# A change to a kernel

A Trainium2 kernel in raw Bass. Each change is traced through the code before it is run; then its result is given, and at the end why.

## The inputs

From the reference program:

~~~python
D_MODEL = 1024
BATCH = 1
SEQ = 256
DEPTH = 2
N_MOD = 6
CONV_CH = 512
CONV_WIDTH = 31
N_HEADS = 8
HEAD_DIM = 64
ATTN_W = N_HEADS * HEAD_DIM
IDX_HEADS = 8
IDX_DIM = 32
TOPK_MAX = 256
Q_BLOCK = 128
ROPE_THETA = 10000.0
INDEX_SCALE = (IDX_DIM ** -0.5) * (IDX_HEADS ** -0.5)
N_BRANCH = 2
N_GROUPS = 4
EXPERTS_PER_GROUP = 8
N_EXPERTS = N_GROUPS * EXPERTS_PER_GROUP
TOP_K_INNER = 2
D_EXPERT = 256
EPS = 1e-6
IN_SIZES = (CONV_CH, CONV_CH, ATTN_W, HEAD_DIM, HEAD_DIM, IDX_HEADS * IDX_DIM, IDX_DIM, IDX_HEADS, N_BRANCH * D_MODEL)
N_IN = 2 * CONV_CH + ATTN_W + 2 * HEAD_DIM + IDX_HEADS * IDX_DIM + IDX_DIM + IDX_HEADS + N_BRANCH * D_MODEL
kernel_name = "hybrid_conformer_dsa_hmoe_adaln"
_drawn_inputs = setup_inputs
def setup_inputs(seed: int = 0) -> dict:
    key = jax.random.key(seed)
    ks = jax.random.split(key, 32)
    f32 = jnp.float32
    def nrm(k, shape, scale):
        return jax.random.normal(k, shape, f32) * scale
    D = D_MODEL
    return {
        "x": nrm(ks[0], (BATCH, SEQ, D), 1.0),
        "c": nrm(ks[1], (BATCH, D), 1.0),
        "w_ada": nrm(ks[2], (DEPTH, D, N_MOD * D), 0.5 * D ** -0.5),
        "b_ada": nrm(ks[3], (DEPTH, N_MOD * D), 0.02),
        "g_norm1": 1.0 + nrm(ks[4], (DEPTH, D), 0.02),
        "w_in": nrm(ks[5], (DEPTH, D, N_IN), D ** -0.5),
        "q_norm_g": 1.0 + nrm(ks[6], (DEPTH, HEAD_DIM), 0.02),
        "k_norm_g": 1.0 + nrm(ks[7], (DEPTH, HEAD_DIM), 0.02),
        "conv_w": nrm(ks[8], (DEPTH, CONV_WIDTH, CONV_CH), CONV_WIDTH ** -0.5),
        "conv_b": nrm(ks[9], (DEPTH, CONV_CH), 0.02),
        "conv_ln_g": 1.0 + nrm(ks[10], (DEPTH, CONV_CH), 0.02),
        "conv_ln_b": nrm(ks[11], (DEPTH, CONV_CH), 0.02),
        "w_conv_out": nrm(ks[12], (DEPTH, CONV_CH, D), CONV_CH ** -0.5),
        "b_conv_out": nrm(ks[13], (DEPTH, D), 0.02),
        "w_attn_out": nrm(ks[14], (DEPTH, ATTN_W, D), ATTN_W ** -0.5),
        "w_out": nrm(ks[15], (DEPTH, D, D), D ** -0.5),
        "g_norm2": 1.0 + nrm(ks[16], (DEPTH, D), 0.02),
        "w_group": nrm(ks[17], (DEPTH, D, N_GROUPS), D ** -0.5),
        "b_group": nrm(ks[18], (DEPTH, N_GROUPS), 0.01),
        "w_router": nrm(ks[19], (DEPTH, D, N_EXPERTS), D ** -0.5),
        "b_router": nrm(ks[20], (DEPTH, N_EXPERTS), 0.01),
        "w_gate": nrm(ks[21], (DEPTH, N_EXPERTS, D, D_EXPERT), D ** -0.5),
        "w_up": nrm(ks[22], (DEPTH, N_EXPERTS, D, D_EXPERT), D ** -0.5),
        "w_down": nrm(ks[23], (DEPTH, N_EXPERTS, D_EXPERT, D), D_EXPERT ** -0.5),
    }
def setup_inputs(seed=0):
    import zlib
    import numpy as np
    out = dict(_drawn_inputs(seed))
    spreads = {}
    factors = {'g_norm1': 5.105,
     'q_norm_g': 8.0,
     'k_norm_g': 8.0,
     'conv_b': 6.818,
     'conv_ln_g': 5.895,
     'conv_ln_b': 8.0,
     'b_conv_out': 8.0,
     'g_norm2': 3.167,
     'b_group': 8.0,
     'b_router': 6.659}
    for name, (base, spread) in spreads.items():
        noise = np.random.default_rng([zlib.crc32(name.encode()), seed]).standard_normal(out[name].shape)
        drawn = base * np.exp(spread * noise) if base else spread * noise
        out[name] = __import__('jax').numpy.asarray(drawn.astype(out[name].dtype))
    for name, factor in factors.items():
        out[name] = (out[name] * factor).astype(out[name].dtype)
    return out
~~~

## The kernel

This version passes the check below. Parts that the changes do not touch are left out, as marked.

~~~python
from collections import namedtuple
from contextlib import ExitStack
import concourse.bass as bass
from concourse import mybir
F32 = mybir.dt.float32
I32 = mybir.dt.int32
ALU = mybir.AluOpType
ACT = mybir.ActivationFunctionType
AX = mybir.AxisListType
P = 128
D = 1024
DC = D // P
T = 256
TC = T // P
DEPTH = 2
N_MOD = 6
CH = 512
CC = CH // P
TAPS = 31
HEADS = 8
HD = 64
# ... lines 22 to 27 left out
NE = GROUPS * EPG
# ... lines 29 to 33 left out
COL_Q = 2 * CH
COL_K = COL_Q + HEADS * HD
# ... lines 36 to 42 stand in the diff
ITEM = 4096
NITEM = 6
EXP = 6144
# ... lines 46 to 56 left out
ROWS = {}
# ... lines 58 to 60 left out
    ROWS[_name] = (_at, _at + _n)
    _at += _n
N_ROWS = _at
N_TAPROWS = TAPS * CC
# ... lines 65 to 90 stand in the diff
            return ctx.enter_context(nc.sbuf_tensor(name, shape, dt))
        const = sb("const", [P, N_CONST])
        ring = sb("ring", [P, RING])
        xT = sb("xT", [P, DC, T])
        hT = sb("hT", [P, DC, T])
        vec = sb("vec", [P, DEPTH, N_ROWS])
        taps = sb("taps", [P, DEPTH, TAPS, CC])
        silu_c = sb("silu_c", [P, DC])
        mod = sb("mod", [P, DEPTH, N_MOD * DC])
# ... lines 100 to 106 left out
        EX = {}
        def lay(table, names, at=0):
# ... lines 109 to 120 left out
        arena = sb("arena", [P, max(end_mix, end_ex)])
        offs = sb("offs", [1, DEPTH, NBLK, NE], I32)
        flag = sb("flag", [1, DEPTH], I32)
        def mix(name):
            return arena[:, MIX[name][0]:MIX[name][1]]
# ... lines 126 to 132 left out
        turned = mix("turned").rearrange("p (n t) -> p n t", t=T)
        IQT, IKT, KT, QT = 0, 2, 3, 4
        scores = mix("scores").rearrange("p (h s) -> p h s", h=HEADS)
        probsT = mix("probsT").rearrange("p (h t) -> p h t", h=HEADS)
# ... lines 137 to 140 left out
        gates = mix("gates").rearrange("p (b c t) -> p b c t", b=2, c=DC)
# ... lines 142 to 156 left out
        sorted_x = ex("sorted").rearrange("p (c s) -> p c s", c=DC)
# ... lines 158 to 164 stand in the diff
        rt = ex("route")
# ... lines 166 to 183 left out
        stage = arena[0:N_ROWS, EX["sorted"][0]:EX["sorted"][0] + DEPTH * P].rearrange("r (l q) -> r l q", l=DEPTH)
        stage_taps = arena[0:N_TAPROWS, EX["sorted"][0] + 256:EX["sorted"][0] + 512].rearrange(
# ... lines 186 to 190 left out
        ident, ones, before, iota = k("ident"), k("ones"), k("before"), k("iota")
# ... lines 192 to 197 left out
        def row(layer, name):
            return vec[:, layer, ROWS[name][0]:ROWS[name][1]]
# ... lines 200 to 202 left out
        ps = ctx.enter_context(nc.psum_tensor("ps", [P, 8, 512], F32))
        def item_slot(i):
            return ring[:, (i % NITEM) * ITEM:(i % NITEM + 1) * ITEM]
        def expert_gate(slot):
            return ring[:, slot * EXP:slot * EXP + 2048].rearrange("p (c n) -> p c n", c=DC)
        def expert_up(slot):
            return ring[:, slot * EXP + 2048:slot * EXP + 4096].rearrange("p (c n) -> p c n", c=DC)
        def expert_down(slot):
# ... lines 211 to 217 stand in the diff
        EACH_LAYER = dict(
            sq_ready=2, ssq_ready=2, std_ready=2, scaled=2 * DC, h_ready=2 * DC, index_rotated=1, q_rms_ready=1,
# ... lines 220 to 223 left out
            merged_ready=4, out_done=2, pad_zero=1, logits_done=1, group_shifted=1, group_exp=1, gap_ready=1,
# ... lines 225 to 231 stand in the diff
                self.sem, self.base = semaphore, base
            def at(self, n):
                return self.sem, n + self.base if self.base else n
        shared = {name: sem(name) for name in EACH_LAYER}
        Signals = namedtuple("Signals", (*EACH_LAYER, *OWN))
        sig = [Signals(*(Signal(shared[n], l * each) for n, each in EACH_LAYER.items()),
                       *(Signal(sem(f"{n}_{l}"), 0) for n in OWN)) for l in range(DEPTH)]
        item_in = [[sem(f"item_in_{l}_{s}") for s in range(NITEM)] for l in range(DEPTH)]
        expert_in = [[sem(f"expert_in_{l}_{s}") for s in range(NEXP)] for l in range(DEPTH)]
        block = ctx.enter_context(nc.Block())
        @block.sync
        def _(sp):
# ... lines 244 to 264 stand in the diff
                        src = w["w_out"][l, :, item[1] * 512:(item[1] + 1) * 512].rearrange("(c p) n -> p c n", p=P)
                        dst = dst.rearrange("p (c n) -> p c n", c=DC)
                    else:
                        src = w["w_" + item[0]][l].rearrange("(c p) n -> p c n", p=P)
                        dst = dst.rearrange("p (c n) -> p c n", c=4)
                    sp.dma_start(dst, src).then_inc(item_in[l][i % NITEM], 16)
                def load_expert(slot, e):
                    def src(name, pattern, **kw):
                        return w[name][l, bass.ds(e, 1)].rearrange(pattern, **kw)
                    sp.dma_start(expert_gate(slot).rearrange("p c n -> p (c n)"),
                                 src("w_gate", "a (p c) n -> p (a c n)", c=DC)).then_inc(expert_in[l][slot], 16)
                    sp.dma_start(expert_up(slot).rearrange("p c n -> p (c n)"),
                                 src("w_up", "a (p c) n -> p (a c n)", c=DC)).then_inc(expert_in[l][slot], 16)
# ... lines 278 to 286 stand in the diff
                        sp.wait_ge(*s.expert_used.at((r - 1) * NEXP + slot + 1))
                        load_expert(slot, r * NEXP + slot)
            for t in range(TC):
                sp.wait_ge(y_kept, 2 * t + 2)
                sp.dma_start(out[0, t * P:(t + 1) * P, :], y_nat[:, t, :]).then_inc(y_out, 16)
            sp.wait_ge(y_out, 16 * TC)
        @block.tensor
        def _(pe):
            mm = nc.tensor.matmul
# ... lines 296 to 302 stand in the diff
            last.then_inc(vec_turned, 1)
            pe.wait_ge(x_in, 16)
# ... lines 305 to 307 left out
                                x_nat[:, t, c * P:(c + 1) * P])
# ... lines 309 to 354 stand in the diff
                    return last
# ... lines 356 to 363 left out
                def attention_unit(t, half):
                    n = (t + 1) * P
                    for h in (range(HEADS) if t == 0 else range(4 * half, 4 * half + 4)):
                        q = slice(HD * (h % 2), HD * (h % 2 + 1))
                        at = h // 2 if t == 0 else h // 2 % 2
                        last = mm(ps[:, 4 + h % 2, at * n:(at + 1) * n],
# ... lines 370 to 384 stand in the diff
                for g, group in enumerate(groups):
                    if g == 3:
                        pe.wait_ge(*s.turn_kept.at(1))
                    for half, (kind, n) in enumerate(group):
                        for t in range(TC):
                            src = ir[:, t, 4 * n:4 * n + 4, :] if kind == "i" else qr[:, t, 2 * n:2 * n + 2, :]
                            o = half * T + t * P
                            last = turn(ps[:, 4 + g % 3, o:o + P], src.rearrange("p h d -> p (h d)"))
# ... lines 393 to 414 stand in the diff
                        last = turn(ps[:, 6 + g, i * P:(i + 1) * P], scores0[:, 4 * g + i, :])
# ... lines 416 to 432 left out
                for h in range(HEADS):
                    for sc in range(TC):
# ... lines 435 to 442 stand in the diff
                        last = turn(ps[:, 6 + c // 2, (c % 2) * T + t * P:(c % 2) * T + (t + 1) * P],
# ... lines 444 to 450 stand in the diff
                        last = mm(ps[:, n // 2, (n % 2) * T:(n % 2 + 1) * T], wt[:, c, n * P:(n + 1) * P],
# ... lines 452 to 460 left out
                wt = item(4)
# ... lines 462 to 469 left out
                for n in range(DC):
                    if n % 4 == 0:
                        wt = item(DC)
# ... lines 473 to 478 left out
                    if n % 4 == 3:
# ... lines 480 to 487 stand in the diff
                        last = mm(ps[:, 4, t * (GROUPS + NE):(t + 1) * (GROUPS + NE)], hT[:, c, t * P:(t + 1) * P],
                                  w_route[:, l, c, :], start=c == 0, stop=c == DC - 1)
                last.then_inc(s.logits_done.sem, 1)
                for g in range(4):
                    t, half = g // 2, g % 2
# ... lines 493 to 523 left out
                def down(slot, h_block, bank):
# ... lines 525 to 531 stand in the diff
                pe.wait_ge(*s.offs_ready.at(1))
                big = pe.value_load(flag[0:1, l:l + 1], min_val=0, max_val=1)
                with pe.If(big == 0):
                    def step_up(e, r, j):
                        pe.wait_ge(expert_in[l][j % NEXP], (r + j // NEXP) * 48 + 48)
                        pe.wait_ge(*s.xe_ready.at(e + 1))
                        if not isinstance(e, int) or e >= 2:
                            pe.wait_ge(*s.hid_ready.at(e - 1))
                        gate_up(j % NEXP, xe[:, j % 2], j % 2).then_inc(s.gu_done.sem, 1)
                    def step_down(e, j):
# ... lines 542 to 548 stand in the diff
                        step_down(j, j)
# ... lines 550 to 573 left out
                for g in range(8):
                    j, half = g // 2, g % 2
# ... lines 576 to 589 left out
            for g in range(4):
                t, half = g // 2, g % 2
                for i in range(4):
                    last = turn(ps[:, 4 + g, i * P:(i + 1) * P], xT[:, 4 * half + i, t * P:(t + 1) * P])
                last.then_inc(y_turned, 1)
# ... lines 595 to 605 stand in the diff
                pool.dma_start(w_route[:, l, :, 0:GROUPS],
                               w["w_group"][l].rearrange("(c p) n -> p c n", p=P)).then_inc(small_in, 16)
                pool.dma_start(w_route[:, l, :, GROUPS:],
                               w["w_router"][l].rearrange("(c p) n -> p c n", p=P)).then_inc(small_in, 16)
                pool.dma_start(b_route[:, l, 0:GROUPS], w["b_group"][l:l + 1, :].to_broadcast([P, GROUPS])).then_inc(small_in, 16)
                pool.dma_start(b_route[:, l, GROUPS:], w["b_router"][l:l + 1, :].to_broadcast([P, NE])).then_inc(small_in, 16)
            for l in range(DEPTH):
# ... lines 613 to 619 stand in the diff
                pool.wait_ge(*s.sorted_kept.at(DC))
# ... lines 621 to 637 left out
        @block.scalar
# ... lines 639 to 672 stand in the diff
                    activate(sq, xT[:, :, :], ACT.Square).then_inc(s.sq_ready.sem, 1)
                    act.wait_ge(*s.ssq_ready.at(n))
                    activate(std[:, :], ps[:, 7, 0:T], ACT.Sqrt, bias=eps, scale=1.0 / D).then_inc(s.std_ready.sem, 1)
                    for c in range(DC):
                        act.wait_ge(*s.scaled.at(DC * (n - 1) + c + 1))
# ... lines 678 to 685 stand in the diff
                act.wait_ge(*s.q_rms_ready.at(1))
                activate(rms, sumsq, ACT.Sqrt, bias=eps, scale=1.0 / HD).then_inc(s.q_std_ready.sem, 1)
# ... lines 688 to 707 left out
                keep_index(0)
# ... lines 709 to 723 stand in the diff
                                   ps[:, 6 + g, :].rearrange("p (h t) -> p h t", t=P)).then_inc(s.prob_kept.sem, 1)
                act.wait_ge(*s.pv_done.at(1))
                for g in range(4):
# ... lines 727 to 734 stand in the diff
                activate(ca, cb, ACT.Square).then_inc(s.ln_sq_ready.sem, 1)
                act.wait_ge(*s.var_ready.at(1))
                activate(std[:, :], ps[:, 7, T:2 * T], ACT.Sqrt, bias=eps, scale=1.0 / CH).then_inc(s.ln_std_ready.sem, 1)
# ... lines 738 to 755 left out
                starts = offs[0:1, l].rearrange("q b e -> q (b e)")
# ... lines 757 to 763 stand in the diff
                        act.wait_ge(*s.gu_done.at(e + 1))
                        if not isinstance(e, int) or e >= 2:
                            act.wait_ge(*s.hid_ready.at(e - 1))
                        activate(act_g[:, j % 2, :], ps[:, j % 2, 0:FC * BLK], ACT.Silu).then_inc(s.act_ready.sem, 1)
                    def step_store(e, j):
# ... lines 769 to 775 stand in the diff
                    with act.Fori(1, NE // 2) as r:
# ... lines 777 to 779 left out
# ... lines 780 to 786 stand in the diff
                    def step_slow(e, b):
                        n = e * NBLK + b
                        act.wait_ge(*s.gu_slow.at(n + 2))
                        activate(act_g[:, 0, :], ps[:, 0, 0:FC * BLK], ACT.Silu).then_inc(s.act_slow.sem, 1)
# ... lines 791 to 809 left out
        def _(dve):
            v = nc.vector
            n_step = Place()
            def mark(ins):
                n_step.n += 1
                ins.then_inc(dve_step, 1)
                return n_step.n
            def sync():
                dve.wait_ge(dve_step, n_step.n)
            def do(ins):
                mark(ins)
# ... lines 821 to 843 stand in the diff
                def norm(n):
                    dve.wait_ge(*s.std_ready.at(n))
                    do(v.reciprocal(rstd[:, :], std[:, :]))
# ... lines 847 to 857 stand in the diff
                    x1, x2 = src[:, :, :, 0:half], src[:, :, :, half:2 * half]
                    o1, o2 = dst[:, :, 0:heads, 0:half], dst[:, :, 0:heads, half:2 * half]
# ... lines 860 to 863 left out
                    mark(tt(t2, x1, sn, ALU.mult))
                    sync()
# ... lines 866 to 879 stand in the diff
                do(v.reciprocal(rms, rms))
                do(tt(qk, qk, rms.rearrange("p (t h) -> p t h", t=TC).unsqueeze(3).to_broadcast(
                    [P, TC, HEADS + 1, HD]), ALU.mult))
# ... lines 883 to 888 stand in the diff
# ... lines 889 to 922 left out
                def convolve(a, b):
                    for tap in range(a, b):
                        for c in range(CC):
                            src, wt = pad[:, c, tap:tap + T], taps[:, l, tap, c:c + 1]
# ... lines 927 to 933 left out
                def normalise(t):
# ... lines 935 to 938 left out
                    for u in range(units):
# ... lines 940 to 943 left out
                        if u < units - 1:
                            mark(last)
                    last.then_inc(s.attn_ready.sem, 1)
# ... lines 947 to 958 stand in the diff
# ... lines 959 to 963 left out
                for c in range(CC):
                    dve.wait_ge(dve_step, at_tap[c])
                    src, wt = pad[:, c, TAPS - 1:], taps[:, l, TAPS - 1, c:c + 1]
# ... lines 967 to 974 left out
                stt(out=cb, in0=ps[:, 7, 0:T].unsqueeze(1).to_broadcast([P, CC, T]), scalar=-1.0 / CH, in1=ca,
                    op0=ALU.mult, op1=ALU.add).then_inc(s.centred.sem, 1)
# ... lines 977 to 999 stand in the diff
                                 scalar=row(l, "b_conv_out")[:, c:c + 1], in1=gates[:, 0, c, :],
                                 op0=ALU.add, op1=ALU.mult))
                    sync()
# ... lines 1003 to 1013 stand in the diff
                        mark(ins)
                    else:
# ... lines 1016 to 1023 stand in the diff
                      b_route[:, l].unsqueeze(1).to_broadcast([P, TC, W]), ALU.add))
# ... lines 1025 to 1156 left out
~~~

## The check

Each version is built for the chip and then run in the instruction-level simulator with its race detector on. The run must end, and the outputs must be finite and agree with the reference within bounds. A version can fail by a data race, a semaphore race, a deadlock, NaN or inf, wrong values, a read of memory that it has not written, or a refusal by the build. The simulator fills memory that was never written with NaN and refuses most reads of bytes that still belong to an earlier tile.

## Change 1, to the kernel above

~~~diff
--- before.py
+++ after.py
@@ -36,7 +36,7 @@
 COL_G = COL_K + 2 * HD + IH * ID + ID + IH
 N_KVI = COL_G - COL_K
 N_IN = COL_G + 2 * D
-BLK = 64
+BLK = 128
 NBLK = T // BLK
 PAIRS = 2 * T
 PADDED = PAIRS + BLK
@@ -65,26 +65,28 @@
 class Place:
     def __init__(self):
         self.item = self.block = self.n = 0
-def mixer_blocks(layer):
-    if layer == 0:
-        return [("M", 0, 0), ("KVI",), ("Q",), ("CA",), ("CB",), ("M", 0, 1), ("G", 0), ("M", 0, 2),
-                ("G", 1), ("M", 1, 0), ("G", 2), ("M", 1, 1), ("M", 1, 2), ("G", 3)]
-    return [("KVI",), ("Q",), ("CA",), ("CB",), ("G", 0), ("G", 1), ("G", 2), ("G", 3)]
+BLOCKS = ("KVI", "Q", "CA", "CB", "G0", "G1", "G2", "G3")
 def mixer_items(layer):
-    items = []
-    for b in mixer_blocks(layer):
-        if b[0] == "M":
-            items += [("ada", b[1], 4 * b[2] + i) for i in range(4)]
-        else:
-            items.append(("in", b))
-    return items + [("attn_out",), ("conv_out",), ("out", 0), ("out", 1)]
-def items_at_block_end(layer):
-    ends, n = [], 0
-    for b in mixer_blocks(layer):
-        n += 4 if b[0] == "M" else 1
-        ends.append(n)
-    return ends
-N_SMALL = DEPTH * (len(ROWS) + 1 + 2 + 2 + 2)
+    def ada(third, l=layer):
+        return [("ada", l, third, i) for i in range(4)]
+    early = ada(1)
+    late = ada(2) + (ada(0, layer + 1) if layer + 1 < DEPTH else [])
+    items = ada(0) if layer == 0 else []
+    items += [("in", "KVI"), early[0], early[1], ("in", "Q"), early[2], ("in", "CA"), early[3]]
+    items += [("in", b) for b in BLOCKS[3:]]
+    items += [("attn_out",), ("conv_out",)] + late[:3] + [("out", 0), ("out", 1)] + late[3:]
+    return items
+def used_by(items):
+    n = {"PE": 0, "DVE": 0}
+    found = []
+    for item in items:
+        who = "DVE" if item[0] == "ada" else "PE"
+        n[who] += 1
+        found.append((who, n[who]))
+    return found
+N_OUT = len(BLOCKS) + 2
+N_STAGE = DEPTH * (len(ROWS) + 1)
+N_SMALL = DEPTH * 6
 def trunk_kernel(nc, w, constants, out):
     with ExitStack() as ctx:
         def sb(name, shape, dt=F32):
@@ -158,7 +160,11 @@
         made = ex("made").rearrange("p (c s) -> p c s", c=DC)
         made_n = arena[:, 0:4 * D].rearrange("p (j d) -> p j d", d=D)
         assert 4 * D <= EX["spread"][0]
-        square2 = made[:, :, 0:T]
+        square2 = mix("gates")[:, 0:DC * T].rearrange("p (c t) -> p c t", c=DC)
+        partial_first = hT[:, :, :].rearrange("p c t -> p (c t)").rearrange("p (i n) -> p i n", i=4)
+        partial_early = mix("gates")[:, DC * T:].rearrange("p (i n) -> p i n", i=4)
+        partial_late = mix("turned").rearrange("p (i n) -> p i n", i=4)
+        partial_next = mix("probsT").rearrange("p (i n) -> p i n", i=4)
         xe = ex("xe").rearrange("p (b c s) -> p b c s", b=2, c=DC)
         act_g = ex("act").rearrange("p (b n) -> p b n", b=2)
         hid = ex("hid").rearrange("p (b f s) -> p b f s", b=2, f=FC)
@@ -211,7 +217,7 @@
             return ring[:, slot * EXP + 4096:slot * EXP + 6144].rearrange("p (f n) -> p f n", f=FC)
         def sem(name):
             return ctx.enter_context(nc.semaphore(name))
-        const_in, x_in, small_in = sem("const_in"), sem("x_in"), sem("small_in")
+        const_in, x_in, stage_in, small_in = sem("const_in"), sem("x_in"), sem("stage_in"), sem("small_in")
         x_turned, vec_turned, vec_kept, silu_c_ready = sem("x_turned"), sem("vec_turned"), sem("vec_kept"), sem("silu_c_ready")
         dve_step = sem("dve_step")
         y_turned, y_kept, y_out = sem("y_turned"), sem("y_kept"), sem("y_out")
@@ -225,7 +231,7 @@
             gap_exp=1, member_ready=1, rank_done=1, hn_turned=4, hn_kept=4, onehot_ready=TC, offs_ready=1,
             sorted_done=DC, sorted_kept=DC, weighted_ready=TC, spread_turned=1, spread_kept=1, tail_zero=1,
             expert_used=NE, experts_done=1, made_turned=8, made_kept=8, final_done=4)
-        OWN = ("item_used", "x_ready", "block_kept", "xe_ready", "gu_done", "act_ready", "hid_ready", "y_stored",
+        OWN = ("item_used", "ada_used", "mod_summed", "x_ready", "block_kept", "xe_ready", "gu_done", "act_ready", "hid_ready", "y_stored",
                "xe_slow", "gu_slow", "act_slow", "hid_slow", "down_slow", "y_slow")
         class Signal:
             def __init__(self, semaphore, base):
@@ -244,21 +250,28 @@
             for l in range(DEPTH):
                 s = sig[l]
                 items = mixer_items(l)
+                users = used_by(items)
+                def wait_used(chosen):
+                    for who, signal in (("PE", s.item_used), ("DVE", s.ada_used)):
+                        counts = [users[i][1] for i in chosen if users[i][0] == who]
+                        if counts:
+                            sp.wait_ge(*signal.at(max(counts)))
                 for i, item in enumerate(items):
                     if i >= NITEM:
-                        sp.wait_ge(*s.item_used.at(i - NITEM + 1))
+                        wait_used([i - NITEM])
                     elif l > 0:
                         last = (i * ITEM + ITEM - 1) // EXP
                         sp.wait_ge(*sig[l - 1].expert_used.at(NE - NEXP + last + 1))
                     dst = item_slot(i)
                     if item[0] == "ada":
-                        _, ml, n = item
+                        _, ml, third, quarter = item
+                        n = 4 * third + quarter
                         src = w["w_ada"][ml, :, n * 512:(n + 1) * 512].rearrange("(c p) n -> p c n", p=P)
                         dst = dst.rearrange("p (c n) -> p c n", c=DC)
                     elif item[0] == "in":
                         b = item[1]
-                        c0, n = {"KVI": (COL_K, N_KVI), "Q": (COL_Q, 512), "CA": (0, 512), "CB": (CH, 512),
-                                 "G": (COL_G + 512 * b[-1] if b[0] == "G" else 0, 512)}[b[0]]
+                        c0, n = {"KVI": (COL_K, N_KVI), "Q": (COL_Q, 512), "CA": (0, 512), "CB": (CH, 512)}.get(
+                            b, (COL_G + 512 * (BLOCKS.index(b) - 4), 512))
                         src = w["w_in"][l, :, c0:c0 + n].rearrange("(c p) n -> p c n", p=P)
                         dst = dst[:, 0:DC * n].rearrange("p (c n) -> p c n", c=DC)
                     elif item[0] == "out":
@@ -278,9 +291,8 @@
                     sp.dma_start(expert_down(slot),
                                  src("w_down", "a (f p) n -> p (a f) n", p=P)).then_inc(expert_in[l][slot], 16)
                 for slot in range(NEXP):
-                    under = [i for i in range(len(items) - NITEM, len(items))
-                             if (i % NITEM) * ITEM < (slot + 1) * EXP and (i % NITEM + 1) * ITEM > slot * EXP]
-                    sp.wait_ge(*s.item_used.at(max(under) + 1))
+                    wait_used([i for i in range(len(items) - NITEM, len(items))
+                               if (i % NITEM) * ITEM < (slot + 1) * EXP and (i % NITEM + 1) * ITEM > slot * EXP])
                     load_expert(slot, slot)
                 with sp.Fori(1, NE // NEXP) as r:
                     for slot in range(NEXP):
@@ -296,7 +308,7 @@
             def turn(dst, src, n_rows=P):
                 return nc.tensor.transpose(dst, src, ident[0:n_rows, 0:n_rows])
             pe.wait_ge(const_in, 16)
-            pe.wait_ge(small_in, 16 * N_SMALL)
+            pe.wait_ge(stage_in, 16 * N_STAGE)
             for l in range(DEPTH):
                 turn(ps[:, 0, l * P:l * P + N_ROWS], stage[:, l, :], N_ROWS)
                 last = turn(ps[:, 0, 256 + l * P:256 + l * P + N_TAPROWS], stage_taps[:, l, :], N_TAPROWS)
@@ -309,46 +321,45 @@
             last.then_inc(x_turned, 1)
             for l in range(DEPTH):
                 s = sig[l]
-                count = Place()
-                def item(c):
-                    i = count.item
+                at = Place()
+                own = [i for i, (who, _) in enumerate(used_by(mixer_items(l))) if who == "PE"]
+                n_ada = 4 if l == 0 else 0
+                def item(c, n=ITEM):
+                    i = own[at.item]
+                    at.item += 1
                     pe.wait_ge(item_in[l][i % NITEM], 16 * (i // NITEM + 1))
-                    count.item += 1
-                    return item_slot(i).rearrange("p (c n) -> p c n", c=c)
-                def run_block(b):
-                    j = count.block
-                    count.block += 1
+                    return item_slot(i)[:, 0:n].rearrange("p (c n) -> p c n", c=c)
+                def run_block():
+                    j = at.block
+                    at.block += 1
                     bank = 2 * (j % 2)
                     if j >= 2:
                         pe.wait_ge(*s.block_kept.at(j - 1))
-                    if b[0] == "M":
-                        for i in range(4):
-                            wt = item(DC)
-                            for n in range(4):
-                                col = 4 * i + n
-                                for c in range(DC):
-                                    last = mm(ps[:, bank, col:col + 1], wt[:, c, n * P:(n + 1) * P],
-                                              silu_c[:, c:c + 1], start=c == 0, stop=c == DC - 1)
-                            last.then_inc(s.item_used.sem, 1)
-                    elif b[0] in ("KVI", "Q"):
-                        n = N_KVI if b[0] == "KVI" else 512
-                        pe.wait_ge(item_in[l][count.item % NITEM], 16 * (count.item // NITEM + 1))
-                        wt = item_slot(count.item)[:, 0:DC * n].rearrange("p (c n) -> p c n", c=DC)
-                        count.item += 1
+                    if BLOCKS[j] in ("KVI", "Q"):
+                        n = N_KVI if BLOCKS[j] == "KVI" else 512
+                        wt = item(DC, DC * n)
                         for t in range(TC):
                             for c in range(DC):
                                 if t == 0:
                                     pe.wait_ge(*s.h_ready.at(c + 1))
                                 last = mm(ps[:, bank + t, 0:n], hT[:, c, t * P:(t + 1) * P], wt[:, c, :],
                                           start=c == 0, stop=c == DC - 1)
-                        last.then_inc(s.item_used.sem, 1)
                     else:
                         wt = item(DC)
                         for n in range(4):
                             for c in range(DC):
                                 last = mm(ps[:, bank + n // 2, (n % 2) * T:(n % 2 + 1) * T],
                                           wt[:, c, n * P:(n + 1) * P], hT[:, c, :], start=c == 0, stop=c == DC - 1)
-                        last.then_inc(s.item_used.sem, 1)
+                    last.then_inc(s.item_used.sem, 1)
+                def sum_modulation(bank, partial, used):
+                    for n in range(4 * 4):
+                        if n % 4 == 0:
+                            pe.wait_ge(*s.ada_used.at(used - 3 + n // 4))
+                        for half in (0, P // 2):
+                            c0 = (n % 4) * P + half
+                            last = mm(ps[half:half + P // 2, bank, n:n + 1], partial[:, n // 4, c0:c0 + P // 2],
+                                      ones[:, 0:1], start=True, stop=True)
+                    last.then_inc(s.mod_summed.sem, 1)
                 def sum_over_channels(dst, src, chunks):
                     for c in range(chunks):
                         last = mm(dst, ones, src[:, c, :], start=c == 0, stop=c == chunks - 1)
@@ -370,15 +381,13 @@
                                   turned[q, QT + h // 2, t * P:(t + 1) * P], turned[q, KT, 0:n],
                                   start=True, stop=True)
                     last.then_inc(s.att_done.sem, 1)
-                blocks = mixer_blocks(l)
-                if blocks[0][0] == "M":
-                    pe.wait_ge(silu_c_ready, 1)
-                    run_block(blocks.pop(0))
+                if l == 0:
+                    sum_modulation(2, partial_first, 4)
                 pe.wait_ge(*s.sq_ready.at(1))
                 sum_over_channels(ps[:, 7, 0:T], square, DC).then_inc(s.ssq_ready.sem, 1)
-                run_block(blocks.pop(0))
-                run_block(blocks.pop(0))
-                run_block(blocks.pop(0))
+                run_block()
+                run_block()
+                run_block()
                 pe.wait_ge(*s.index_rotated.at(1))
                 pe.wait_ge(*s.q_rotated.at(1))
                 groups = ((("i", 0), ("i", 1)), (("i", 2), ("q", 4)), (("q", 0), ("q", 1)), (("q", 2), ("q", 3)))
@@ -393,22 +402,19 @@
                     last.then_inc(s.turn_done.sem, 1)
                 pe.wait_ge(*s.turn_kept.at(4))
                 index_unit(0)
-                run_block(blocks.pop(0))
+                run_block()
                 pe.wait_ge(*s.index_kept.at(1))
                 index_unit(1)
-                run_block(blocks.pop(0))
-                run_block(blocks.pop(0))
+                run_block()
                 pe.wait_ge(*s.index_kept.at(2))
+                sum_modulation(6, partial_early, n_ada + 4)
                 attention_unit(0, 0)
-                if l == 0:
-                    run_block(blocks.pop(0))
                 pe.wait_ge(*s.att_masked.at(1))
                 attention_unit(1, 0)
-                run_block(blocks.pop(0))
+                run_block()
                 pe.wait_ge(*s.att_masked.at(2))
                 attention_unit(1, 1)
-                if l == 0:
-                    run_block(blocks.pop(0))
+                run_block()
                 pe.wait_ge(*s.att_exp.at(8))
                 for g in range(2):
                     for i in range(4):
@@ -435,8 +441,7 @@
                         last = mm(ps[:, 5, h * HD:(h + 1) * HD], probsT[:, h, sc * P:(sc + 1) * P],
                                   kvi[:, sc, HD:2 * HD], start=sc == 0, stop=sc == TC - 1)
                 last.then_inc(s.pv_done.sem, 1)
-                while blocks:
-                    run_block(blocks.pop(0))
+                run_block()
                 pe.wait_ge(*s.attn_ready.at(2))
                 for c in range(4):
                     for t in range(TC):
@@ -444,7 +449,7 @@
                                     attn[:, t, 2 * c:2 * c + 2, :].rearrange("p h d -> p (h d)"))
                 last.then_inc(s.attn_turned.sem, 1)
                 pe.wait_ge(*s.attn_kept.at(1))
-                pe.wait_ge(*s.block_kept.at(count.block))
+                pe.wait_ge(*s.block_kept.at(len(BLOCKS)))
                 wt = item(4)
                 for n in range(DC):
                     for c in range(4):
@@ -480,8 +485,11 @@
                         last.then_inc(s.item_used.sem, 1)
                     elif n % 2:
                         last.then_inc(s.out_done.sem, 1)
+                sum_modulation(4, partial_late, n_ada + 8)
                 pe.wait_ge(*s.sq_ready.at(2))
                 sum_over_channels(ps[:, 7, 0:T], square2, DC).then_inc(s.ssq_ready.sem, 1)
+                if l + 1 < DEPTH:
+                    sum_modulation(5, partial_next, n_ada + 12)
                 pe.wait_ge(*s.h_ready.at(2 * DC))
                 for t in range(TC):
                     for c in range(DC):
@@ -525,7 +533,7 @@
                     wt = expert_down(slot)
                     for c in range(DC):
                         for f in range(FC):
-                            last = mm(ps[:, bank, c * BLK:(c + 1) * BLK], wt[:, f, c * P:(c + 1) * P],
+                            last = mm(ps[:, bank + c // 4, c % 4 * BLK:(c % 4 + 1) * BLK], wt[:, f, c * P:(c + 1) * P],
                                       h_block[:, f, :], start=f == 0, stop=f == FC - 1)
                     return last
                 pe.wait_ge(*s.sorted_kept.at(DC))
@@ -542,7 +550,7 @@
                         pe.wait_ge(*s.hid_ready.at(e + 1))
                         if not isinstance(e, int) or e >= 2:
                             pe.wait_ge(*s.y_stored.at(e - 1))
-                        down(j, hid[:, j % 2], 2 + j % 2).then_inc(s.expert_used.sem, 1)
+                        down(j, hid[:, j % 2], 2 + 2 * (j % 2)).then_inc(s.expert_used.sem, 1)
                     step_up(0, 0, 0)
                     for j in range(NEXP):
                         step_up(j + 1, 0, j + 1)
@@ -595,11 +603,6 @@
         @block.gpsimd
         def _(pool):
             for l in range(DEPTH):
-                for name, (r0, r1) in ROWS.items():
-                    src = w[name][0] if name == "c" else w[name][l]
-                    pool.dma_start(stage[r0:r1, l, :], src.rearrange("(r q) -> r q", q=P)).then_inc(small_in, 16)
-                pool.dma_start(stage_taps[:, l, :],
-                               w["conv_w"][l].rearrange("k (c q) -> (k c) q", q=P)).then_inc(small_in, 16)
                 pool.dma_start(qk_gain[:, l, 0:HEADS, :],
                                w["q_norm_g"][l:l + 1, :].unsqueeze(1).to_broadcast([P, HEADS, HD])).then_inc(small_in, 16)
                 pool.dma_start(qk_gain[:, l, HEADS, :], w["k_norm_g"][l:l + 1, :].to_broadcast([P, HD])).then_inc(small_in, 16)
@@ -613,7 +616,8 @@
                 s = sig[l]
                 pool.wait_ge(*s.x_ready.at(1))
                 pool.memset(pad[:, :, 0:TAPS - 1], 0.0).then_inc(s.pad_zero.sem, 1)
-                pool.wait_ge(*s.x_ready.at(2))
+                pool.wait_ge(*s.ssq_ready.at(2))
+                pool.wait_ge(*s.mod_summed.at(2 + (l == 0) + (l + 1 < DEPTH)))
                 pool.memset(sorted_x[:, :, PAIRS:PADDED], 0.0).then_inc(s.tail_zero.sem, 1)
                 pool.wait_ge(*s.tail_zero.at(1))
                 pool.wait_ge(*s.offs_ready.at(1))
@@ -639,34 +643,37 @@
         def _(act):
             activate = nc.scalar.activation
             act.dma_start(const[:, :], constants).then_inc(const_in, 16)
+            for l in range(DEPTH):
+                for name, (r0, r1) in ROWS.items():
+                    src = w[name][0] if name == "c" else w[name][l]
+                    act.dma_start(stage[r0:r1, l, :], src.rearrange("(r q) -> r q", q=P)).then_inc(stage_in, 16)
+                act.dma_start(stage_taps[:, l, :],
+                              w["conv_w"][l].rearrange("k (c q) -> (k c) q", q=P)).then_inc(stage_in, 16)
             act.dma_start(x_nat, w["x"][0].rearrange("(t p) d -> p t d", p=P)).then_inc(x_in, 16)
             act.wait_ge(vec_kept, 2)
             activate(silu_c[:, :], row(0, "c"), ACT.Silu).then_inc(silu_c_ready, 1)
             for l in range(DEPTH):
                 s = sig[l]
-                blocks = mixer_blocks(l)
-                ends = items_at_block_end(l)
-                count = Place()
+                at = Place()
                 def keep_block():
-                    j = count.block
-                    count.block += 1
-                    b, bank = blocks[j], 2 * (j % 2)
-                    act.wait_ge(*s.item_used.at(ends[j]))
+                    j = at.block
+                    at.block += 1
+                    b, bank = BLOCKS[j], 2 * (j % 2)
+                    act.wait_ge(*s.item_used.at(j + 1))
                     pair = ps[:, bank:bank + 2, :].rearrange("p b (n t) -> p (b n) t", t=T)
-                    if b[0] == "M":
-                        last = nc.scalar.copy(mod[:, b[1], 16 * b[2]:16 * b[2] + 16], ps[:, bank, 0:16])
-                    elif b[0] == "KVI":
+                    if b == "KVI":
                         nc.scalar.copy(qk[:, :, HEADS, :], ps[:, bank:bank + 2, 0:HD])
                         last = nc.scalar.copy(kvi, ps[:, bank:bank + 2, 0:N_KVI])
-                    elif b[0] == "Q":
+                    elif b == "Q":
                         last = nc.scalar.copy(qk[:, :, 0:HEADS, :].rearrange("p t h d -> p t (h d)"),
                                               ps[:, bank:bank + 2, :])
-                    elif b[0] == "CA":
+                    elif b == "CA":
                         last = nc.scalar.copy(ca, pair)
-                    elif b[0] == "CB":
+                    elif b == "CB":
                         last = activate(cb, pair, ACT.Sigmoid)
                     else:
-                        last = activate(gates[:, b[1] // 2, 4 * (b[1] % 2):4 * (b[1] % 2) + 4, :], pair, ACT.Sigmoid)
+                        g = j - 4
+                        last = activate(gates[:, g // 2, 4 * (g % 2):4 * (g % 2) + 4, :], pair, ACT.Sigmoid)
                     last.then_inc(s.block_kept.sem, 1)
                 def norm(n, sq, shift):
                     act.wait_ge(*s.x_ready.at(n))
@@ -678,8 +685,6 @@
                         activate(hT[:, c, :], hT[:, c, :], ACT.Identity,
                                  bias=modulation(l, shift)[:, c:c + 1]).then_inc(s.h_ready.sem, 1)
                 act.wait_ge(const_in, 16)
-                if l == 0:
-                    keep_block()
                 norm(1, square, SHIFT1)
                 keep_block()
                 keep_block()
@@ -709,15 +714,11 @@
                 keep_block()
                 keep_index(1)
                 keep_block()
-                keep_block()
-                if l == 0:
-                    keep_block()
                 exponentials(0)
                 keep_block()
                 exponentials(1)
-                if l == 0:
-                    keep_block()
                 exponentials(2)
+                keep_block()
                 for g in range(2):
                     act.wait_ge(*s.prob_turned.at(g + 1))
                     nc.scalar.copy(probsT[:, 4 * g:4 * g + 4, 0:P],
@@ -727,8 +728,7 @@
                     act.wait_ge(*s.prob_turned.at(2 + g + 1))
                     nc.scalar.copy(probsT[:, 2 * g:2 * g + 2, :],
                                    ps[:, 6 + g % 2, :].rearrange("p (h t) -> p h t", t=T)).then_inc(s.prob_kept.sem, 1)
-                while count.block < len(blocks):
-                    keep_block()
+                keep_block()
                 act.wait_ge(*s.attn_turned.at(1))
                 nc.scalar.copy(attnT, ps[:, 6:8, :].rearrange("p b (n t) -> p (b n) t", t=T)).then_inc(s.attn_kept.sem, 1)
                 act.wait_ge(*s.centred.at(1))
@@ -757,7 +757,7 @@
                 def store(n, bank):
                     at = act.value_load(starts[0:1, bass.ds(n, 1)], min_val=0, max_val=PAIRS)
                     return nc.scalar.copy(made[:, :, bass.ds(at, BLK)],
-                                          ps[:, bank, :].rearrange("p (c s) -> p c s", c=DC))
+                                          ps[:, bank:bank + 2, :].rearrange("p b (c s) -> p (b c) s", s=BLK))
                 with act.If(big == 0):
                     act.preload_act_table(ACT.Silu)
                     def step(e, j):
@@ -769,7 +769,7 @@
                         act.wait_ge(*s.expert_used.at(e + 1))
                         if not isinstance(e, int) or e >= 1:
                             act.wait_ge(*s.y_stored.at(e))
-                        store(e, 2 + j % 2).then_inc(s.y_stored.sem, 1)
+                        store(e, 2 + 2 * (j % 2)).then_inc(s.y_stored.sem, 1)
                     step(0, 0)
                     step(1, 1)
                     step_store(0, 0)
@@ -780,7 +780,7 @@
                         step_store(r * 2, 0)
                     act.wait_ge(*s.expert_used.at(NE))
                     act.wait_ge(*s.y_stored.at(NE - 1))
-                    store(NE - 1, 3).then_inc(s.experts_done.sem, 1)
+                    store(NE - 1, 4).then_inc(s.experts_done.sem, 1)
                 with act.Else():
                     act.preload_act_table(ACT.Silu)
                     act.sem_inc(s.y_slow.sem, 1)
@@ -821,23 +821,32 @@
                 sync()
             tt, ts, stt, red = v.tensor_tensor, v.tensor_scalar, v.scalar_tensor_tensor, v.tensor_reduce
             dve.wait_ge(const_in, 16)
-            dve.wait_ge(small_in, 16 * N_SMALL)
             dve.wait_ge(vec_turned, 1)
             v.tensor_copy(vec[:, :, :], ps[:, 0, 0:256].rearrange("p (l r) -> p l r", l=DEPTH)[:, :, 0:N_ROWS]).then_inc(vec_kept, 1)
             v.tensor_copy(taps[:, :, :, :].rearrange("p l k c -> p l (k c)"),
                           ps[:, 0, 256:512].rearrange("p (l r) -> p l r", l=DEPTH)[:, :, 0:N_TAPROWS]).then_inc(vec_kept, 1)
-            dve.wait_ge(x_turned, 1)
-            v.tensor_copy(xT[:, :, :].rearrange("p c t -> p (c t)"),
-                          ps[:, 4:8, :].rearrange("p b n -> p (b n)")).then_inc(sig[0].x_ready.sem, 1)
             dve.wait_ge(vec_kept, 2)
-            def bias_modulation(ml, a, b):
-                m = mod[:, ml, a:b]
-                return tt(m, m, row(ml, "b_ada")[:, a:b], ALU.add)
             for l in range(DEPTH):
                 s = sig[l]
-                blocks = mixer_blocks(l)
-                ends = items_at_block_end(l)
-                n_items = len(mixer_items(l))
+                users = used_by(mixer_items(l))
+                own = [i for i, (who, _) in enumerate(users) if who == "DVE"]
+                at = Place()
+                def ada_item(partial):
+                    i, n = own[at.item], at.item
+                    at.item += 1
+                    dve.wait_ge(item_in[l][i % NITEM], 16 * (i // NITEM + 1))
+                    wt = item_slot(i).rearrange("p (c n) -> p c n", c=DC)
+                    acc = partial[:, n % 4, :]
+                    do(ts(acc, wt[:, 0, :], silu_c[:, 0:1], None, ALU.mult))
+                    for c in range(1, DC - 1):
+                        do(stt(out=acc, in0=wt[:, c, :], scalar=silu_c[:, c:c + 1], in1=acc,
+                               op0=ALU.mult, op1=ALU.add))
+                    stt(out=acc, in0=wt[:, DC - 1, :], scalar=silu_c[:, DC - 1:DC], in1=acc,
+                        op0=ALU.mult, op1=ALU.add).then_inc(s.ada_used.sem, 1)
+                def keep_modulation(ml, third, bank, nth):
+                    dve.wait_ge(*s.mod_summed.at(nth))
+                    a, b = 16 * third, 16 * third + 16
+                    do(tt(mod[:, ml, a:b], ps[:, bank, 0:16], row(ml, "b_ada")[:, a:b], ALU.add))
                 def gains(n, scale, g):
                     return stt(out=gain[:, l, n, :], in0=modulation(l, scale), scalar=1.0, in1=row(l, g),
                                op0=ALU.add, op1=ALU.mult)
@@ -847,11 +856,23 @@
                     for c in range(DC):
                         stt(out=hT[:, c, :], in0=xT[:, c, :], scalar=gain[:, l, n - 1, c:c + 1], in1=rstd[:, :],
                             op0=ALU.mult, op1=ALU.mult).then_inc(s.scaled.sem, 1)
+                summed = 0
                 if l == 0:
-                    dve.wait_ge(*s.block_kept.at(1))
-                    do(bias_modulation(0, 0, 16))
+                    dve.wait_ge(silu_c_ready, 1)
+                    ada_item(partial_first)
+                    ada_item(partial_first)
+                    dve.wait_ge(x_turned, 1)
+                    v.tensor_copy(xT[:, :, :].rearrange("p c t -> p (c t)"),
+                                  ps[:, 4:8, :].rearrange("p b n -> p (b n)")).then_inc(s.x_ready.sem, 1)
+                    ada_item(partial_first)
+                    ada_item(partial_first)
+                    dve.wait_ge(*s.x_ready.at(1))
+                    summed = 1
+                    keep_modulation(0, 0, 2, summed)
                 do(gains(0, SCALE1, "g_norm1"))
                 norm(1)
+                ada_item(partial_early)
+                ada_item(partial_early)
                 def rotate(dst, src, cos, sin, heads, half):
                     shape = [P, TC, heads, half]
                     cs, sn = cos.unsqueeze(2).to_broadcast(shape), sin.unsqueeze(2).to_broadcast(shape)
@@ -866,14 +887,16 @@
                     mark(tt(o1, o1, t1, ALU.subtract))
                     mark(tt(o2, o2, t2, ALU.add))
                     sync()
-                first = 1 if l == 0 else 0
-                dve.wait_ge(*s.block_kept.at(first + 1))
+                dve.wait_ge(*s.block_kept.at(1))
                 index = kvi[:, :, 2 * HD:2 * HD + (IH + 1) * ID].rearrange("p t (h d) -> p t h d", d=ID)
                 iweight = kvi[:, :, N_KVI - IH:N_KVI]
                 rotate(ir, index, cos_i, sin_i, IH + 1, ID // 2)
                 v.tensor_copy(ir[:, :, IH + 1:IH + 4, :],
                               ir[:, :, IH:IH + 1, :].to_broadcast([P, TC, 3, ID])).then_inc(s.index_rotated.sem, 1)
-                dve.wait_ge(*s.block_kept.at(first + 2))
+                ada_item(partial_early)
+                if l == 0:
+                    dve.wait_ge(small_in, 16 * N_SMALL)
+                dve.wait_ge(*s.block_kept.at(2))
                 do(tt(tmp, qk, qk, ALU.mult))
                 red(sumsq.rearrange("p (t h) -> p t h", t=TC), tmp, AX.X, ALU.add).then_inc(s.q_rms_ready.sem, 1)
                 dve.wait_ge(*s.q_std_ready.at(1))
@@ -883,6 +906,7 @@
                 do(tt(qk, qk, qk_gain[:, l].unsqueeze(1).to_broadcast([P, TC, HEADS + 1, HD]), ALU.mult))
                 rotate(qr, qk, cos_h, sin_h, HEADS + 1, HD // 2)
                 v.tensor_copy(qr[:, :, HEADS + 1, :], qr[:, :, HEADS, :]).then_inc(s.q_rotated.sem, 1)
+                ada_item(partial_early)
                 def add_index(t, heads):
                     n = (t + 1) * P
                     acc = iscore[:, t, 0:n]
@@ -947,12 +971,13 @@
                 dve.wait_ge(*s.index_kept.at(1))
                 add_index(0, range(IH))
                 select(0)
-                dve.wait_ge(*s.block_kept.at(first + 4))
+                dve.wait_ge(*s.block_kept.at(4))
                 dve.wait_ge(*s.pad_zero.at(1))
                 mark(tt(pad[:, :, TAPS - 1:], ca, cb, ALU.mult))
                 dve.wait_ge(*s.index_kept.at(2))
                 add_index(1, range(IH))
                 select(1)
+                keep_modulation(l, 1, 6, summed + 1)
                 mask(0)
                 mask(1)
                 convolve(0, 12)
@@ -977,23 +1002,21 @@
                 dve.wait_ge(*s.ln_std_ready.at(1))
                 do(v.reciprocal(rstd[:, :], std[:, :]))
                 tt(cb, cb, rstd[:, :].unsqueeze(1).to_broadcast([P, CC, T]), ALU.mult).then_inc(s.ln_ready.sem, 1)
-                dve.wait_ge(*s.block_kept.at(len(blocks)))
-                if l == 0:
-                    mark(bias_modulation(0, 16, 48))
-                    mark(bias_modulation(1, 0, 48))
-                    sync()
+                dve.wait_ge(*s.block_kept.at(len(BLOCKS)))
                 for p in range(4):
                     if p < 3:
                         dve.wait_ge(*s.ya_done.at(p + 1))
                     else:
-                        dve.wait_ge(*s.item_used.at(n_items - 3))
+                        dve.wait_ge(*s.item_used.at(N_OUT - 1))
                     g = gates[:, 1, 2 * p:2 * p + 2, :]
                     tt(g, ps[:, p, :].rearrange("p (n t) -> p n t", t=T), g, ALU.mult).then_inc(s.ya_used.sem, 1)
                 for p in range(4):
                     if p < 3:
+                        ada_item(partial_late)
+                    if p < 3:
                         dve.wait_ge(*s.yc_done.at(p + 1))
                     else:
-                        dve.wait_ge(*s.item_used.at(n_items - 2))
+                        dve.wait_ge(*s.item_used.at(N_OUT))
                     for n in range(2):
                         c = 2 * p + n
                         mark(stt(out=gates[:, 0, c, :], in0=ps[:, 4 + p, n * T:(n + 1) * T],
@@ -1003,11 +1026,15 @@
                     dve.wait_ge(*s.ya_used.at(p + 1))
                     tt(merged[:, 2 * p:2 * p + 2, :], gates[:, 0, 2 * p:2 * p + 2, :],
                        gates[:, 1, 2 * p:2 * p + 2, :], ALU.add).then_inc(s.merged_ready.sem, 1)
+                ada_item(partial_late)
+                if l + 1 < DEPTH:
+                    for _ in range(4):
+                        ada_item(partial_next)
                 for c in range(DC):
                     if c % 4 == 1 or c % 4 == 0:
                         dve.wait_ge(*s.out_done.at(c // 4 + 1))
                     else:
-                        dve.wait_ge(*s.item_used.at(n_items - 1 + c // 4))
+                        dve.wait_ge(*s.item_used.at(N_OUT + 1 + c // 4))
                     ins = stt(out=xT[:, c, :], in0=ps[:, c // 2, (c % 2) * T:(c % 2 + 1) * T],
                               scalar=modulation(l, GATE1)[:, c:c + 1], in1=xT[:, c, :], op0=ALU.mult, op1=ALU.add)
                     if c < DC - 1:
@@ -1016,8 +1043,11 @@
                         sync()
                         ins.then_inc(s.x_ready.sem, 1)
                 dve.wait_ge(*s.x_ready.at(2))
+                keep_modulation(l, 2, 4, summed + 2)
                 do(gains(1, SCALE2, "g_norm2"))
                 norm(2)
+                if l + 1 < DEPTH:
+                    keep_modulation(l + 1, 0, 5, summed + 3)
                 dve.wait_ge(*s.logits_done.at(1))
                 W = GROUPS + NE
                 do(tt(logits, ps[:, 4, 0:TC * W].rearrange("p (t n) -> p t n", n=W),
~~~

### Trace

Step 1. Inventory, in diff order.
- BLK 64→128: NBLK 4→2, PADDED 576→640.
- `mixer_blocks` is replaced by `BLOCKS`, a new `mixer_items`, `used_by`, N_OUT=10, N_STAGE and N_SMALL=DEPTH*6.
- square2 moves into gates. New views: partial_first (hT), partial_early (second half of gates), partial_late (turned), partial_next (probsT).
- New semaphores: stage_in, ada_used, mod_summed.
- SP: waits split by user, and the ada address is decoded anew.
- PE: stage_in wait, new `item`, new `run_block`, `sum_modulation` on banks 2, 6, 4, 5, moved blocks; expert down now spans two banks.
- Pool: fewer loads, a new guard before the tail memset. ACT: stage loads, keep order, two-bank store.
- DVE: ada products, `keep_modulation`, new counts.

Step 2. DMA counts. ACT issues len(ROWS)+1 loads per layer on stage_in, so the total is 16*N_STAGE. Pool issues two gains, two w_route and two b_route per layer: six, so 16*DEPTH*6. Both waits ask for the full total, so partial increments cannot satisfy them. PE no longer waits on small_in before reading w_route. DVE takes that wait before its Q normalisation in layer 0. PE's logits need `h_ready.at(2 * DC)`, which follows ACT, `scaled` and that DVE wait, so they are ordered.

Step 3. Item lists. Layer 0: ada 0-3, KVI 4, early 5 and 6, Q 7, early 8, CA 9, early 10, CB 11, G0-G3 12-15, attn 16, conv 17, late 18-20, out 21-22, late 23, next 24-27. Layer 1: KVI 0, early 1-2, Q 3, early 4, CA 5, early 6, CB 7, G 8-11, attn 12, conv 13, late 14-16, out 17-18, late 19.
PE uses twelve per layer. attn is use 9 = N_OUT-1, conv is 10, outs are 11 and 12 = N_OUT+1+c//4. The DVE waits match. Blocks are uses 1-8, matching ACT's `item_used.at(j + 1)`.

Step 4. Can loads and users deadlock? Load 6 waits ada use 1; load 10 waits KVI; load 12 waits early 6, DVE use 6. DVE consumes 5 and 6 after norm(1), 8 after index rotation, 10 after Q rotation. Load 10 needs only KVI, already used then. Late 18-20 wait G0-G2. Item 23 waits conv, which DVE itself waited for. Item 27 waits out0; PE's out0 needs merged_ready, given before DVE asks for 24-27. Each wait points backwards; no cycle.
Layer 1's item 6 waits KVI, also early enough. The last six items of layer 0, 22-27, cover ring slots 4, 5, 0, 1, 2, 3. Expert slot 0 covers items 24 and 25, and the DVE count holds it back until both are read.

Step 5. `ada_item` on DVE. Products 0 to 6 are followed by `sync()`; the last increments ada_used without a mark. The next item writes another quarter, `n % 4`, so no read follows the unwaited write. The scalar is silu_c [P,1], and DVE waits silu_c_ready. Both SBUF tensors start at partition 0.
Counts: layer 0 sums wait 1-4, 5-8, 9-12, 13-16; layer 1 waits 1-4 and 5-8. They agree with the issues.

Step 6. `sum_modulation` shapes. lhsT is [128,64], rhs is ones [128,1], output is 64 partitions starting at 0 or 64, legal column tiles. start=True clears only bits in the bank and quadrants; no column is accumulated later, so earlier columns keep their data. Column n is item n//4, chunk n%4, w_ada column 512*(n//4)+128*(n%4). It matches mod column 16*third+n.

Step 7. Bank 2 first sum: DVE reads it before norm(1), and Q's writes to bank 2 need h_ready, so they follow. partial_first lies in hT, overwritten only after mod_summed 1. The x transposes use banks 4-7, disjoint from 2.
Bank 6: PE writes after index_kept 2 and turn_kept 4. DVE reads after select(1) and before mask(0). The next printed writer, prob turning, waits att_exp 8, downstream of the masks. Ordered.

Step 8. partial_early against the G2/G3 gates. PE sums it before attention_unit(0,0); G2 comes after attention_unit(1,1). ACT writes gates[:,1] only after item_used 7. TensorE matmuls complete in program order, by the Trainium skill's TensorE page, so the partial has been read. Whether a scratch name aliases gates between norm(1) and the sum depends on unprinted layout lines.

Step 9. Block order. PE: KVI, Q, CA, CB, G0, attention(0,0), attention(1,0), G1, attention(1,1), G2, PV, G3. ACT prints CB, G0, exponentials(0), G1, exponentials(1) and (2), G2, prob copies, G3. The third early keep is in an omitted range; the old layer-1 count needs it there too. G1 waits block_kept 4, G2 waits 5 and G3 waits 6; those keeps do not depend on the waiting block. No loop.

Step 10. Late sums. turned has eight units of 256 = 2048 columns, and probsT 8*256 = 2048; each holds 4*512. Their attention readers finish before attn_ready and ya. Bank 4 is written after the outs, which required all merged_ready and so DVE's reads of banks 4-7. DVE reads bank 4 before norm(2), and logits overwrite it only after h_ready.
Bank 5 is read after norm(2). DVE takes logits_done only afterwards, but PE goes on to hidden hn transposes whose banks are not printed. That ordering stays unproved if they touch bank 5.

Step 11. Arena handover. square2 is in gates[0], already consumed by merged. The Pool memset waits ssq_ready 2 and mod_summed 4 in layer 0 (four sums) or 2 in layer 1 (two sums). Both equal the last sum, and all readers of the partials are done. DVE's route writes come after logits_done, also behind PE's sums.

Step 12. Modulation use. GATE1 and SHIFT2 fall in the middle third, kept before the outs if the six keep their usual order. SCALE2 and the final gate are kept before gains(1). Layer 1's first third is kept in layer 0. `do` syncs each before use, and ACT's biases follow `scaled`.

Step 13. BLK=128. Gate output is FC*BLK=256 columns, so gate and up together fit 512. Down writes chunks 0-3 in the first bank and 4-7 in the next, four times 128 columns each. Pairs are banks 2-3 and 4-5; ACT reads `bank:bank+2` in the same order. The last expert is odd, so bank 4 is right. Reuse waits y_stored(e-1). The largest start is 512, and 512+128=640=PADDED. Overlapping stores are chained by y_stored. Hidden users of banks 4-5 before the experts cannot be checked. The space total cannot be formed.

Step 14. Weighing: no printed line yields a fault. The riskiest new access is partial_early in gates[1], closed by item_used 7 coming behind mod_summed on PE. The remaining risks are the bank 5 read beside hidden transposes, expert banks 4-5 and arena aliases, each a possible data race. The forecast is a pass.

Verdict before the run: it passes the check (chance of passing: 73 in 100).

### Result

The version passed the check.

## Why change 1 passed

A near version failed with a data race:

~~~text
RaceCondition: Single-core race (core 0)
WRITE(arena) without proper synchronization with prior op READ(arena) which is PE instruction #599, but this WRITE is only synchronized with PE instructions through #596.
Prior Instruction I-991 :  PE Matmult out=[dt.float32@ps_set+2561:[[4096, 64], [1, 1]]] in=[dt.float32@const_set+128:[[1633, 128], [1, 1]], dt.float32@arena_set+9424:[[19304, 128], [1, 64]]] start_tensor_calc=True stop_tensor_calc=True tile_size=(128, 64) tile_position=(0, 0) 
Current Instruction I-4337 :  PL Memset wait:S[mod_summed_0]>=3 out=[dt.float32@arena_set+5632:[[19304, 128], [640, 8], [1, 128]]] mode=Const constant=0  update:S[tail_zero]++1
~~~

From that version to this one:

~~~diff
--- before.py
+++ after.py
@@ -618,5 +618,5 @@
                 pool.memset(pad[:, :, 0:TAPS - 1], 0.0).then_inc(s.pad_zero.sem, 1)
                 pool.wait_ge(*s.ssq_ready.at(2))
-                pool.wait_ge(*s.mod_summed.at(3 if l + 1 < DEPTH else 2))
+                pool.wait_ge(*s.mod_summed.at(2 + (l == 0) + (l + 1 < DEPTH)))
                 pool.memset(sorted_x[:, :, PAIRS:PADDED], 0.0).then_inc(s.tail_zero.sem, 1)
                 pool.wait_ge(*s.tail_zero.at(1))
~~~

The change places `partial_next` in the arena space of `probsT`, and PE reads it late. PE issues `sum_modulation(5, partial_next, n_ada + 12)` after the matmuls that raise `ssq_ready`, so Pool's `pool.wait_ge(*s.ssq_ready.at(2))` does not cover those reads. The line that does is `pool.wait_ge(*s.mod_summed.at(2 + (l == 0) + (l + 1 < DEPTH)))`. Layer 0 makes four sums (first, early, late, next), so it waits for 4; layer 1 makes two and waits for 2.

The near version waited for 3 in layer 0, which is only the late sum. Its message names the pair. PE #599 writes `ps` at 2561, which is bank 5, column 1, and reads arena elements 9424 to 9487. The Pool memset writes 128 elements every 640 from 5632. Its seventh run, 9472 to 9599, overlaps 9472 to 9487. Synchronisation reached only #596, likely the last matmul of the `ssq_ready` group, since #599 would then be the third matmul of the next sum. In layer 1 both versions wait for 2.

The deciding rule is the count of sums in the code; the message confirms it. The effect of the near fault on a chip was not run.

The trace in hindsight. Step 11 decided it: waits of 4 and 2 equal the last sum of each layer.

Step 6 is false for the later thirds: "w_ada column 512*(n//4)+128*(n%4)" leaves out 2048*third. Step 9 is false in "the old layer-1 count needs it there too": the old `while count.block < len(blocks)` would absorb a missing keep.

Step 14 ranked `partial_early` riskiest, while the near run broke on `partial_next`. Steps 8, 9, 10, 12 and 13 rest partly on left-out lines (aliases, a keep, sizes, the order of the six modulations, later bank users). The pass settles bank 5, banks 4-5 and the arena aliases for the simulator only.

To carry over. When partial sums reuse an arena that another engine later clears, count the signalling calls per layer, conditional ones included, and check that the clearing engine waits for the last one. A wait on an earlier signal from the same reader does not cover reads issued after it.
